# Cutting the temporary tiles of the gated linear attention path: in-place decay factors, in-place value transposes and outputs, gate product in place, and head normalisation queued earlier

A Trainium2 kernel in Tile, reviewed for correctness before it was run.

## The reference

~~~python
import jax
import jax.numpy as jnp
from jax import lax
import numpy as np
D_MODEL = 1024
BATCH = 1
SEQ = 1024
DEPTH = 1
DEC_BATCH = 8
DEC_SEQ = 1
PAST_LEN = 8192
PAGE_SIZE = 128
GLA_HEADS = 4
GLA_DK = D_MODEL // 8
GLA_DV = D_MODEL // 4
GLA_RANK = 16
GLA_GATE_NORM = 16.0
GLA_CHUNK = 32
SC_WIDTH = D_MODEL
SC_CONV_W = 3
RG_WIDTH = D_MODEL
RG_BLOCKS = 8
RG_BLOCK = RG_WIDTH // RG_BLOCKS
RG_CONV_W = 4
RG_C = 8.0
N_BRANCH = 3
RMS_EPS = 1e-6
IN_WIDTHS = (
    GLA_HEADS * GLA_DK,
    GLA_HEADS * GLA_DK,
    GLA_HEADS * GLA_DV,
    GLA_HEADS * GLA_DV,
    GLA_RANK,
    SC_WIDTH,
    SC_WIDTH,
    SC_WIDTH,
    SC_WIDTH,
    RG_WIDTH,
    RG_WIDTH,
    N_BRANCH * D_MODEL,
)
N_IN = sum(IN_WIDTHS)
kernel_name = 'hybrid_gla_shortconv_rglru_step'
def rms_norm(x, g):
    xf = x.astype(jnp.float32)
    y = xf * lax.rsqrt(jnp.mean(xf * xf, axis=-1, keepdims=True) + RMS_EPS)
    return (y * g.astype(jnp.float32)).astype(x.dtype)
def split_cols(z):
    offs = np.cumsum(np.array(IN_WIDTHS))[:-1].tolist()
    return jnp.split(z, offs, axis=-1)
def causal_dwconv(u, buf, w):
    W = w.shape[0]
    T = u.shape[1]
    full = jnp.concatenate([buf.astype(u.dtype), u], axis=1)
    y = full[:, 0:T] * w[0]
    for j in range(1, W):
        y = y + full[:, j:j + T] * w[j]
    return y, full[:, T:]
def gla_chunked(q, k, v, log_a, s0):
    B, T, H, _ = q.shape
    C = min(GLA_CHUNK, T)
    n = -(-T // C)
    pad = n * C - T
    def blocks(a):
        a = jnp.pad(a, ((0, 0), (0, pad), (0, 0), (0, 0)))
        return a.reshape(B, n, C, H, a.shape[-1]).transpose(1, 0, 3, 2, 4)
    qb, kb, vb = blocks(q), blocks(k), blocks(v)
    bb = jnp.cumsum(blocks(log_a), axis=3)
    causal = jnp.tril(jnp.ones((C, C), dtype=bool))
    def step(S, inp):
        qc, kc, vc, bc = inp
        qe = qc * jnp.exp(bc)
        ke = kc * jnp.exp(-bc)
        att = jnp.where(causal, jnp.einsum('bhtd,bhsd->bhts', qe, ke), 0.0)
        o = jnp.einsum('bhts,bhsv->bhtv', att, vc) + jnp.einsum('bhtd,bhdv->bhtv', qe, S)
        b_end = bc[:, :, -1:, :]
        kd = kc * jnp.exp(b_end - bc)
        S = jnp.exp(b_end[:, :, 0, :])[..., None] * S + jnp.einsum('bhsd,bhsv->bhdv', kd, vc)
        return S, o
    S, ob = lax.scan(step, s0, (qb, kb, vb, bb))
    o = ob.transpose(1, 0, 3, 2, 4).reshape(B, n * C, H, -1)[:, :T]
    return o, S
def rg_lru(xc, h0, w_a, b_a, w_x, b_x, lam):
    B, T, D = xc.shape
    xb = xc.reshape(B, T, RG_BLOCKS, RG_BLOCK)
    r = jax.nn.sigmoid(jnp.einsum('btni,nij->btnj', xb, w_a).reshape(B, T, D) + b_a)
    i = jax.nn.sigmoid(jnp.einsum('btni,nij->btnj', xb, w_x).reshape(B, T, D) + b_x)
    log_a = -RG_C * r.astype(jnp.float32) * jax.nn.softplus(-lam.astype(jnp.float32))
    a = jnp.exp(log_a)
    bterm = jnp.sqrt(-jnp.expm1(2.0 * log_a)) * (i * xc).astype(jnp.float32)
    bterm = bterm.at[:, 0].add(a[:, 0] * h0.astype(jnp.float32))
    def comb(left, right):
        a1, b1 = left
        a2, b2 = right
        return a1 * a2, a2 * b1 + b2
    _, h = lax.associative_scan(comb, (a, bterm), axis=1)
    return h, h[:, -1]
def mixer_block(x, c, s_gla, s_sc, s_rgc, s_rgh,
                w_ada, b_ada, norm_g, w_in, gla_w_a, gla_b_a, gla_ng, gla_wb,
                sc_cw, sc_wb, rg_cw, rg_cb, rg_wa, rg_ba, rg_wx, rg_bx, rg_lam, rg_wb,
                b_merge, w_out):
    B, T, _ = x.shape
    mod = jax.nn.silu(c) @ w_ada + b_ada
    shift, scale, gate = jnp.split(mod[:, None, :], 3, axis=-1)
    h = rms_norm(x, norm_g) * (1 + scale) + shift
    (zq, zk, zv, zg_gla, zlr, zb, zc, zh, zg_sc, zx, zg_rg, zm) = split_cols(h @ w_in)
    q = zq.reshape(B, T, GLA_HEADS, GLA_DK).astype(jnp.float32) * (GLA_DK ** -0.5)
    k = zk.reshape(B, T, GLA_HEADS, GLA_DK).astype(jnp.float32)
    v = zv.reshape(B, T, GLA_HEADS, GLA_DV).astype(jnp.float32)
    log_a = jax.nn.log_sigmoid((zlr @ gla_w_a + gla_b_a).astype(jnp.float32)) / GLA_GATE_NORM
    log_a = log_a.reshape(B, T, GLA_HEADS, GLA_DK)
    o, new_gla = gla_chunked(q, k, v, log_a, s_gla.astype(jnp.float32))
    o = rms_norm(o, gla_ng).reshape(B, T, GLA_HEADS * GLA_DV).astype(x.dtype)
    y_gla = (o * jax.nn.silu(zg_gla)) @ gla_wb
    uc, new_sc = causal_dwconv(zc * zh, s_sc, sc_cw)
    y_sc = (zb * uc * jax.nn.silu(zg_sc)) @ sc_wb
    xc, new_rgc = causal_dwconv(zx, s_rgc, rg_cw)
    xc = xc + rg_cb
    hr, new_rgh = rg_lru(xc, s_rgh, rg_wa, rg_ba, rg_wx, rg_bx, rg_lam)
    y_rg = (hr.astype(x.dtype) * jax.nn.silu(zg_rg)) @ rg_wb
    g1, g2, g3 = jnp.split(jax.nn.sigmoid(zm + b_merge), 3, axis=-1)
    out = (g1 * y_gla + g2 * y_sc + g3 * y_rg) @ w_out
    return (x + gate * out, new_gla.astype(s_gla.dtype), new_sc.astype(s_sc.dtype),
            new_rgc.astype(s_rgc.dtype), new_rgh.astype(s_rgh.dtype))
def trunk(x, c, s_gla, s_sc, s_rgc, s_rgh, final_gain, layer_params):
    n_gla, n_sc, n_rgc, n_rgh = [], [], [], []
    for l in range(DEPTH):
        x, g, sc, rc, rh = mixer_block(x, c, s_gla[l], s_sc[l], s_rgc[l], s_rgh[l],
                                       *[p[l] for p in layer_params])
        n_gla.append(g)
        n_sc.append(sc)
        n_rgc.append(rc)
        n_rgh.append(rh)
    return (rms_norm(x, final_gain), jnp.stack(n_gla), jnp.stack(n_sc),
            jnp.stack(n_rgc), jnp.stack(n_rgh))
def setup_inputs(seed: int = 0) -> dict:
    key = jax.random.key(seed)
    ks = jax.random.split(key, 32)
    f32 = jnp.float32
    def nrm(k, shape, s):
        return jax.random.normal(k, shape, f32) * s
    D = D_MODEL
    HDK = GLA_HEADS * GLA_DK
    HDV = GLA_HEADS * GLA_DV
    u = jax.random.uniform(ks[27], (DEPTH, RG_WIDTH), f32, 0.9, 0.999)
    s = u ** (1.0 / RG_C)
    rg_lambda = jnp.log(s) - jnp.log1p(-s)
    return {
        'x_prompt': nrm(ks[0], (BATCH, SEQ, D), 1.0),
        'x_sample': nrm(ks[1], (DEC_BATCH, DEC_SEQ, D), 1.0),
        'c_prompt': nrm(ks[2], (BATCH, D), 1.0),
        'c_sample': nrm(ks[3], (DEC_BATCH, D), 1.0),
        'state_gla': nrm(ks[4], (DEPTH, DEC_BATCH, GLA_HEADS, GLA_DK, GLA_DV), 0.5),
        'state_sc_conv': nrm(ks[5], (DEPTH, DEC_BATCH, SC_CONV_W - 1, SC_WIDTH), 1.0),
        'state_rg_conv': nrm(ks[6], (DEPTH, DEC_BATCH, RG_CONV_W - 1, RG_WIDTH), 1.0),
        'state_rg_h': nrm(ks[7], (DEPTH, DEC_BATCH, RG_WIDTH), 1.0),
        'w_ada': nrm(ks[8], (DEPTH, D, 3 * D), 0.5 * D ** -0.5),
        'b_ada': nrm(ks[9], (DEPTH, 3 * D), 0.02),
        'norm_gain': 1.0 + nrm(ks[10], (DEPTH, D), 0.02),
        'w_in': nrm(ks[11], (DEPTH, D, N_IN), D ** -0.5),
        'gla_w_alpha': nrm(ks[12], (DEPTH, GLA_RANK, HDK), GLA_RANK ** -0.5),
        'gla_b_alpha': nrm(ks[13], (DEPTH, HDK), 0.5),
        'gla_norm_gain': 1.0 + nrm(ks[14], (DEPTH, GLA_DV), 0.02),
        'gla_w_branch': nrm(ks[15], (DEPTH, HDV, D), HDV ** -0.5),
        'sc_conv_w': nrm(ks[16], (DEPTH, SC_CONV_W, SC_WIDTH), SC_CONV_W ** -0.5),
        'sc_w_branch': nrm(ks[17], (DEPTH, SC_WIDTH, D), SC_WIDTH ** -0.5),
        'rg_conv_w': nrm(ks[18], (DEPTH, RG_CONV_W, RG_WIDTH), RG_CONV_W ** -0.5),
        'rg_conv_b': nrm(ks[19], (DEPTH, RG_WIDTH), 0.02),
        'rg_w_a': nrm(ks[20], (DEPTH, RG_BLOCKS, RG_BLOCK, RG_BLOCK), RG_BLOCK ** -0.5),
        'rg_b_a': nrm(ks[21], (DEPTH, RG_WIDTH), 0.02),
        'rg_w_x': nrm(ks[22], (DEPTH, RG_BLOCKS, RG_BLOCK, RG_BLOCK), RG_BLOCK ** -0.5),
        'rg_b_x': nrm(ks[23], (DEPTH, RG_WIDTH), 0.02),
        'rg_lambda': rg_lambda,
        'rg_w_branch': nrm(ks[24], (DEPTH, RG_WIDTH, D), RG_WIDTH ** -0.5),
        'b_merge': nrm(ks[25], (DEPTH, N_BRANCH * D), 0.02),
        'w_out': nrm(ks[26], (DEPTH, D, D), D ** -0.5),
        'final_gain': 1.0 + nrm(ks[28], (D,), 0.02),
    }
def reference(x_prompt, x_sample, c_prompt, c_sample, state_gla, state_sc_conv, state_rg_conv,
              state_rg_h, w_ada, b_ada, norm_gain, w_in, gla_w_alpha, gla_b_alpha, gla_norm_gain,
              gla_w_branch, sc_conv_w, sc_w_branch, rg_conv_w, rg_conv_b, rg_w_a, rg_b_a, rg_w_x,
              rg_b_x, rg_lambda, rg_w_branch, b_merge, w_out, final_gain):
    layer_params = (w_ada, b_ada, norm_gain, w_in, gla_w_alpha, gla_b_alpha, gla_norm_gain,
                    gla_w_branch, sc_conv_w, sc_w_branch, rg_conv_w, rg_conv_b, rg_w_a, rg_b_a,
                    rg_w_x, rg_b_x, rg_lambda, rg_w_branch, b_merge, w_out)
    bp = x_prompt.shape[0]
    dt = x_prompt.dtype
    z_gla = jnp.zeros((DEPTH, bp, GLA_HEADS, GLA_DK, GLA_DV), dt)
    z_sc = jnp.zeros((DEPTH, bp, SC_CONV_W - 1, SC_WIDTH), dt)
    z_rgc = jnp.zeros((DEPTH, bp, RG_CONV_W - 1, RG_WIDTH), dt)
    z_rgh = jnp.zeros((DEPTH, bp, RG_WIDTH), dt)
    y_prompt, gla_p, sc_p, rgc_p, rgh_p = trunk(x_prompt, c_prompt, z_gla, z_sc, z_rgc, z_rgh,
                                                final_gain, layer_params)
    y_sample, gla_s, sc_s, rgc_s, rgh_s = trunk(x_sample, c_sample, state_gla, state_sc_conv,
                                                state_rg_conv, state_rg_h, final_gain, layer_params)
    return (y_prompt, y_sample, gla_p, sc_p, rgc_p, rgh_p, gla_s, sc_s, rgc_s, rgh_s)
_drawn_inputs = setup_inputs
def setup_inputs(seed=0):
    import zlib
    import numpy as np
    out = dict(_drawn_inputs(seed))
    spreads = {}
    factors = {'gla_norm_gain': 35.235, 'rg_b_a': 8.0, 'rg_b_x': 8.0, 'b_merge': 8.0, 'final_gain': 7.288}
    for name, (base, spread) in spreads.items():
        noise = np.random.default_rng([zlib.crc32(name.encode()), seed]).standard_normal(out[name].shape)
        drawn = base * np.exp(spread * noise) if base else spread * noise
        out[name] = jnp.asarray(drawn.astype(out[name].dtype))
    for name, factor in factors.items():
        out[name] = (out[name] * factor).astype(out[name].dtype)
    return out
~~~

## The kernel before

This version deadlocked:

~~~text
DeadlockException: Deadlock detected!
Tile rgw_7715 (needed by I-7716, InstDMACopy from kernel.py::741) is waiting for a slot of tag 'rgw' (without tag= or offset=, a tile's tag is its name) of pool 'small' (bufs=1); all of that tag's slots are held by rgw_6729.
Tile rgwh_6731 (needed by I-6733, InstActivation from kernel.py::128) is waiting for a slot of tag 'rgwh' (without tag= or offset=, a tile's tag is its name) of pool 'small' (bufs=1); all of that tag's slots are held by rgwh_5726.
Tile sl_2218 (needed by I-2220, InstTensorTensor from kernel.py::129) is waiting for a slot of tag 'tmp' of pool 'bigp' (bufs=11); all of that tag's slots are held by k_2034, la_2132, o0_1350, o1_1351, q_1930, s0_2212, sh_2217, sz_1775, sz_1808, vt0_2180, zst_688.
Tile ms_ps_2318 (needed by I-2319, InstMatmult from kernel.py::667) is waiting for a slot of tag 'gp' of pool 'gpp' (bufs=2); all of that tag's slots are held by ms_ps_2286, ms_ps_2298.
Tile m1_c_2387 (needed by I-2388, InstMatmult from kernel.py::278) is waiting for a slot of tag 'slot0' of pool 'slot_pool' (bufs=1); all of that tag's slots are held by v1_c_2110.
Tile gg1w1_h_2587 (needed by I-2589, InstActivation from kernel.py::128) is waiting for a slot of tag 'whi' of pool 'wz_pool' (bufs=5); all of that tag's slots are held by m1w1_h_2266, m1w3_h_2481, m1w4_h_2529, m1w6_h_2350, m1w7_h_2441.
[cut]
~~~

Parts that the change does not touch are left out, as marked.

~~~python
import numpy as np
import concourse.bass as bass
import concourse.tile as tile
from concourse import mybir
F32 = mybir.dt.float32
F32R = mybir.dt.float32r
U32 = mybir.dt.uint32
AF = mybir.ActivationFunctionType
OP = mybir.AluOpType
P = 128
D = 1024
KT = 8
T = 1024
NS = 8
TT = T + NS
HW = TT // 2
TH = T // 2
HS = NS // 2
CW = HW // 2
CH = 344
NC3 = 3
EPS = 1e-6
H = 4
DK = 128
DV = 256
NRES = 28
NTMP = 11
NSNAP = 5
WRAW, WSPL = 3, 5
AHEAD = 3
EX = (False, True, False, False)
ADA = ("res", "res", "res", "res")
FIRST_AFTER = (0, 2)
ORDER = (
# ... lines 35 to 37 left out
AFF_V = (0, 1, 2, 3)
POOL_J = (4, 5, 6, 7)
RG_IDLE = (6, 1)
CHAIN = (4, 3)
O_Q, O_V, O_GG, O_LR, O_B = 0, 1024, 2048, 3072, 3088
F_Q, F_K, F_V, F_GG, F_LR, F_B, F_C, F_H, F_GS, F_X, F_GR, F_M = (
    0, 4, 8, 16, 24, 25, 33, 41, 49, 57, 65, 73)
PCOLS = {}
# ... lines 46 to 53 left out
NPC = _pcol_layout()
# ... lines 55 to 61 left out
PAIRS = _pairs()
def build(tc, a):
    nc = tc.nc
    from contextlib import ExitStack
    with ExitStack() as ctx:
        const = ctx.enter_context(tc.tile_pool(name="const", bufs=1))
        bigp = ctx.enter_context(tc.tile_pool(name="bigp", bufs=2))
        small = ctx.enter_context(tc.tile_pool(name="small", bufs=2))
        dram = ctx.enter_context(tc.tile_pool(name="dram", bufs=1, space=bass.MemoryType.DRAM))
        gpp = ctx.enter_context(tc.tile_pool(name="gpp", bufs=2, space=bass.MemoryType.PSUM))
        zctx = ExitStack()
        wz_pool = zctx.enter_context(tc.tile_pool(name="wz_pool", bufs=2))
        slot_pool = zctx.enter_context(tc.tile_pool(name="slot_pool", bufs=1, space=bass.MemoryType.PSUM))
        def bt(tag, name, dt=F32):
            return bigp.tile([P, TT], dt, name=name, tag=tag, bufs={"res": NRES, "tmp": NTMP}[tag])
        def tmp(name, dt=F32):
            return bt("tmp", name, dt)
        def sm(shape, name, bufs=2, dt=F32):
            return small.tile(shape, dt, name=name, tag=name, bufs=bufs)
        def snap_tile(name):
            return bigp.tile([P, HW], F32, name=name, tag="snap", bufs=NSNAP)
        slot_n = [0]
        def slot(name):
            i = slot_n[0] % 3
            slot_n[0] += 1
            return slot_pool.tile([P, 2, 512], F32, name=name, tag=f"slot{i}", bufs=1)
        def gpt(name):
            return gpp.tile([P, 512], F32, name=name, tag="gp", bufs=2)
# ... lines 90 to 104 left out
        def ct(shape, name, dt=F32):
            return const.tile(shape, dt, name=name)
# ... lines 107 to 129 left out
        def wspl(name):
            return (wz_pool.tile([P, 512], F32R, name=name + "_h", tag="whi", bufs=WSPL),
                    wz_pool.tile([P, 512], F32R, name=name + "_l", tag="wlo", bufs=WSPL))
        def wraw(name):
            return wz_pool.tile([P, 1024], F32, name=name + "_r", tag="wraw", bufs=WRAW)
# ... lines 135 to 260 left out
        def group_rstd():
# ... lines 262 to 265 left out
            for s in range(2):
# ... lines 267 to 270 left out
                act.activation(c2(half(rstd, s)), pv(ps), AF.Copy)
        def product(ps, w, i, ks=range(4), first=True, last=True):
            whi, wlo = w
            for k in ks:
# ... lines 275 to 281 left out
        SEQ = (1, 2, 6, 5, 7, 3, 4)
        class Pair:
# ... lines 284 to 290 left out
            def prep(self, i):
                a11, a12 = self.r1[:, :512], self.r1[:, 512:]
                a21, a22 = self.r2[:, :512], self.r2[:, 512:]
                if i == 6:
                    self.s3 = wz_pool.tile([P, 512], F32, name=self.name + "s3", tag="s3", bufs=1)
# ... lines 296 to 302 left out
                split(src, *self.w[i])
            def snap(self, ps, name, scale=1.0):
                s = snap_tile(self.name + name)
                act.activation(c2(s), pv(ps), AF.Copy, scale=scale)
# ... lines 307 to 317 left out
            def post(self, i):
# ... lines 319 to 322 left out
                elif i == 2:
                    u.c11(self.b, self.s1)
                elif i == 6:
                    self.u2 = self.snap(self.c, "u2", sc)
# ... lines 327 to 334 left out
                elif i == 4:
                    u.c21(self.c)
        def add_ps(dst, ps, s, scale=None):
            if scale is None:
                vec.tensor_add(c2(dst), pv(ps), c2(s))
            else:
                vec.scalar_tensor_tensor(c2(dst), pv(ps), scale, c2(s), op0=OP.mult, op1=OP.add)
        def silu_half(dst, src, view):
            act.activation(view(dst), src, AF.Sigmoid)
            vec.tensor_mul(view(dst), src, view(dst))
        def flat(t):
            return t
# ... lines 347 to 349 left out
        def first_split(i):
            w = bt("res", "wlr", F32R)[:, :1024]
            act.activation(w, raws["lr"], AF.Copy)
            wl = w.rearrange("p (k m) -> p k m", k=KT)[:, :, 96:]
            vec.tensor_sub(wl, raws["lr"].rearrange("p (k m) -> p k m", k=KT)[:, :, 96:], wl.bitcast(F32))
            first["w"] = w
        def lr_mm(ps_of, k, i, start, stop):
            for n, x in enumerate(hop[i, k % 4]):
                for c in range(2):
                    pe.matmul(ps_of(c), first["w"][:, k * P:(k + 1) * P], x[:, c * CW:(c + 1) * CW],
                              start=(start and n == 0), stop=(stop and n == 1))
        pairs = []
        def first_mm(k):
            if k == 0:
                pairs[0].load()
                for i in (1, 2):
                    pairs[0].prep(i)
                first_ps.append(slot("lr_ps"))
            lr_mm(lambda c: first_ps[0][:, c, :CW], k, 1, k == 0, False)
            lr_mm(lambda c: first_ps[0][:, c, :CW], k + 4, 2, False, k == 3)
            for i in (1, 2):
                pairs[0].mm(i, ks=(k,), last=True) if k == 0 else product(
                    (pairs[0].c, pairs[0].b)[i - 1], pairs[0].w[i], i, ks=(k,), first=False)
        was = ct([P, 512], "was", F32R)
# ... lines 374 to 376 left out
        def alpha_split():
            act.activation(was, raws["was"], AF.Copy)
            vec.tensor_sub(was[64:96], raws["was"][64:96], was[64:96].bitcast(F32))
        us = [dram.tile([8, P, TT], F32, name=f"us{i}") for i in range(3)]
        gs = [dram.tile([8, P, TT], F32, name=f"gs{i}") for i in range(3)]
        pps = [dram.tile([8, P, TT], F32, name=f"pps{i}") for i in range(2)]
        vscr = [dram.tile([NS, DV], F32, name=f"vscr{i}") for i in range(H)]
# ... lines 384 to 410 left out
        for i in range(2):
            t = ct([P, P], f"att{i}")
            vec.memset(t, 0.0)
            att_b.append(t)
        def alpha_input(p0, pg):
            zst = tmp("zst", F32R)
            gp.memset(zst[64:128].bitcast(F32), 1.0)
            for lo, hi in ((0, 80), (96, 112)):
                act.activation(c2(half(zst, 0))[lo:hi], pv(p0)[lo:hi], AF.Copy)
                for c in range(2):
                    act.activation(c2(half(zst, 1))[lo:hi, c], pg[c][lo:hi, :CW], AF.Copy)
            vec.tensor_sub(c2(half(zst, 0))[32:64], pv(p0)[32:64], c2(half(zst, 0))[32:64].bitcast(F32))
            for c in range(2):
# ... lines 424 to 427 left out
        att_n = [0]
        heads = [dict() for _ in range(H)]
        class QK:
            scale = float(DK ** -0.5)
            def __init__(self, h):
                self.hd = heads[h]
            def c11(self, ps, s):
                self.hd["q"] = tmp("q")
                add_ps(half(self.hd["q"], 0), ps, s, self.scale)
            def c12(self, ps, s):
                add_ps(half(self.hd["q"], 1), ps, s, self.scale)
            def c22(self, u3, s5):
                self.hd["k"] = tmp("k")
                vec.tensor_add(half(self.hd["k"], 1), u3, s5)
            def c21(self, ps):
                act.activation(c2(half(self.hd["k"], 0)), pv(ps), AF.Copy)
        def alpha_steps(h):
            hd = heads[h]
            def alpha(c):
# ... lines 447 to 449 left out
                cs = slice(c * CH, (c + 1) * CH)
                pe.matmul(pa, was[:, h * P:(h + 1) * P], zst[0][:, cs], start=True, stop=True)
                vec.tensor_scalar(hd["b"][:, cs], pa, 0.0, None, op0=OP.min)
                vec.scalar_tensor_tensor(hd["ab"][:, cs], hd["b"][:, cs], 2.0, pa, op0=OP.mult, op1=OP.subtract)
            def decay():
                ab, b = hd["ab"], hd["b"]
                act.activation(ab, ab, AF.Exp)
                act.activation(ab, ab, AF.Ln, bias=one1)
                vec.tensor_sub(b, b, ab)
                hd["ela"] = ela = sm([P, NS], "ela")
                act.activation(hs(ela), smp(b), AF.Exp, scale=1.0 / 16)
                for g in range(8):
                    gsl = gcols(g)
                    vec.tensor_tensor_scan(b[:, gsl], ones_s, b[:, gsl], 0.0, op0=OP.mult, op1=OP.add)
            steps = [idle] * 4
            for c in range(NC3):
                steps.extend([lambda c=c: alpha(c), idle, idle])
            return steps + [decay]
        def gcols(g):
            o = HW * (g // 4) + P * (g % 4)
            return slice(o, o + P)
        def g128(t):
            return t.rearrange("p (g t) -> p g t", t=128)
        def g64(t):
            return t.rearrange("p (g t) -> p g t", t=64)
        def gla_half(h, i):
            hd = heads[h]
            q, k, b = (hd[n][:, i * HW:i * HW + TH] for n in ("q", "k", "b"))
            qk = tmp("qmkd")
            qm, kd = qk[:, :TH], qk[:, HW:HW + TH]
            tq = tmp("tq3")
            t, q3 = tq[:, :TH], tq[:, HW:HW + TH]
            kx = tmp("kx")
            b64, b128 = g64(b), g128(b)
            vec.tensor_sub(g64(t), b64, b64[:, :, 31:32].to_broadcast([P, 8, 64]))
            act.activation(qm, t, AF.Exp, scale=1.0 / 16)
            vec.tensor_mul(qm, qm, q)
            x = kx[:, :768].rearrange("p (g b t) -> p g b t", g=4, b=3)
            act.activation(x[:, :, 0:3:2], t.rearrange("p (g b t) -> p g b t", b=2, t=64), AF.Exp, scale=-1.0 / 16)
            vec.tensor_sub(x[:, :, 1], b128[:, :, 95:96].to_broadcast([P, 4, 64]), b128[:, :, :64])
            act.activation(x[:, :, 1], x[:, :, 1], AF.Exp, scale=1.0 / 16)
            k4 = g128(k)
            vec.tensor_mul(x[:, :, 0:2], x[:, :, 0:2], k4[:, :, :64].unsqueeze(2).to_broadcast([P, 4, 2, 64]))
            vec.tensor_mul(x[:, :, 2], x[:, :, 2], k4[:, :, 64:])
            vec.tensor_sub(g128(kd), b128[:, :, 127:128].to_broadcast([P, 4, 128]), b128)
            act.activation(kd, kd, AF.Exp, scale=1.0 / 16)
            vec.tensor_mul(kd, kd, k)
            act.activation(q3, b, AF.Exp, scale=1.0 / 16)
            eB = sm([P, 4], "eB")
            vec.tensor_copy(eB, g128(q3)[:, :, 127])
            vec.tensor_mul(q3, q3, q)
            hd[i] = dict(kx=kx, qm=qm, kd=kd, q3=q3, eB=eB)
        def gla_states(h):
            hd = heads[h]
            for n, src in (("qs", "q"), ("ks", "k")):
                hd[n] = sm([P, NS], n)
                vec.tensor_copy(hs(hd[n]), smp(hd[src]))
        class V:
            def __init__(self, h):
                self.h, self.hd = h, heads[h]
            def c11(self, ps, s):
                self.hd["vt"] = [tmp("vt0")]
                add_ps(half(self.hd["vt"][0], 0), ps, s)
            def c12(self, ps, s):
                add_ps(half(self.hd["vt"][0], 1), ps, s)
            def c22(self, u3, s5):
                self.hd["vt"].append(tmp("vt1"))
                vec.tensor_add(half(self.hd["vt"][1], 1), u3, s5)
            def c21(self, ps):
                act.activation(c2(half(self.hd["vt"][1], 0)), pv(ps), AF.Copy)
        def v_steps(h):
            hd = heads[h]
            steps = []
            def tr(g2, j):
                if j == 0:
                    hd["vps"] = gpt("vps")
                g, d = 2 * g2 + j // 2, j % 2
                pe.transpose(hd["vps"][:, j * P:(j + 1) * P], hd["vt"][d][:, gcols(g)], ident)
                if j == 3:
                    if g2 % 2 == 0:
                        hd.setdefault("v", []).append(tmp("v"))
                    act.activation(hd["v"][g2 // 2][:, (g2 % 2) * 512:(g2 % 2) * 512 + 512], hd["vps"], AF.Copy)
            def samples():
                vs = sm([P, 2, NS], "vs8", 1)
                for d in range(2):
                    vec.tensor_copy(hs(vs[:, d]), smp(hd["vt"][d]))
                ps = gpt("vsp")
                for d in range(2):
                    pe.matmul(ps[0:NS, d * P:(d + 1) * P], vs[:, d], ident, start=True, stop=True)
                vsm = sm([NS, DV], "vsm", 1)
                act.activation(vsm, ps[0:NS, :DV], AF.Copy)
                sp.dma_start(vscr[h], vsm)
            for g2 in range(4):
                for j in range(4):
                    steps.append(lambda g2=g2, j=j: tr(g2, j))
            return steps + [samples]
        def chain_steps(h):
            hd = heads[h]
            hd["o"], st = [], {}
            steps = []
            def vg(g):
                return hd["v"][g // 4][:, (g % 4) * DV:(g % 4 + 1) * DV]
            def sa(g):
                if g == 0:
                    hd["o"].extend([tmp("o0"), tmp("o1")])
                s = hd[g // 4]
                gl = g % 4
                pa = gpt("pa")
                for i in range(2):
                    o0 = gl * 192 + 64 * i
                    pe.matmul(pa[:, 64 * i:64 * i + 64], s["kx"][:, o0:o0 + P],
                              s["qm"][:, gl * P + 64 * i:gl * P + 64 * i + 64], start=True, stop=True)
                pe.transpose(pa[:, P:2 * P], s["kd"][:, gl * P:(gl + 1) * P], ident)
                att = att_b[att_n[0] % 2]
                att_n[0] += 1
                vec.copy_predicated(att, cmask, pa[:, :P])
                kdT = sm([P, P], "kdT", 3)
                act.activation(kdT, pa[:, P:2 * P], AF.Copy)
                st[g] = (att, kdT)
            def sb(g):
                s = hd[g // 4]
                gl = g % 4
                att, kdT = st.pop(g)
                po = gpt("po")
                S = st.get("S")
                for d in range(2):
                    ds = slice(d * P, (d + 1) * P)
                    if g:
                        pe.matmul(po[:, ds], S[:, ds], s["q3"][:, gl * P:(gl + 1) * P], start=True, stop=False)
                    pe.matmul(po[:, ds], vg(g)[:, ds], att, start=(g == 0), stop=True)
                pe.matmul(po[:, DV:2 * DV], kdT, vg(g), start=True, stop=True)
                for d in range(2):
                    act.activation(hd["o"][d][:, gcols(g)], po[:, d * P:(d + 1) * P], AF.Copy)
                Sn = sm([P, DV], "S", 2)
                if g:
                    vec.scalar_tensor_tensor(Sn, S, s["eB"][:, gl:gl + 1], po[:, DV:2 * DV], op0=OP.mult, op1=OP.add)
                else:
                    vec.tensor_copy(Sn, po[:, DV:2 * DV])
                st["S"] = Sn
            steps.append(lambda: sa(0))
            steps.extend([idle] * (CHAIN[0] + 1))
            for g in range(8):
                steps.append(lambda g=g: sb(g))
                if g < 7:
                    steps.append(lambda g=g: sa(g + 1))
                    steps.extend([idle] * CHAIN[0])
            steps.append(lambda: sp.dma_start(a["o_gla_p"][h], st["S"]))
            return steps
        def sample_steps(h):
            hd = heads[h]
            steps, sts = [], []
            def state(hf):
                if hf == 0:
                    hd["pos"] = gpt("pos")
                st = tmp("st")
                b4 = "p (b v) -> p b v"
                bs = slice(4 * hf, 4 * hf + 4)
                sp.dma_start(st[:, :1024].rearrange(b4, b=4), a["state_gla"][h][:, bs, :])
                vb = tmp("vb")
                src = vscr[h][bs, :]
                sp.dma_start(vb[:, :1024].rearrange(b4, b=4),
                             bass.AP(tensor=src.tensor, offset=src.offset, ap=[[0, P], [DV, 4], [1, DV]]))
                for i in range(4):
                    bb = 4 * hf + i
                    cs = slice(i * DV, (i + 1) * DV)
                    vec.tensor_scalar(vb[:, cs], vb[:, cs], hd["ks"][:, bb:bb + 1], None, op0=OP.mult)
                    vec.scalar_tensor_tensor(st[:, cs], st[:, cs], hd["ela"][:, bb:bb + 1], vb[:, cs],
                                             op0=OP.mult, op1=OP.add)
                sts.append(st)
                sp.dma_start(a["o_gla_s"][h][:, bs, :], st[:, :1024].rearrange(b4, b=4))
            def mm(bb, d):
                i = bb % 4
                pe.matmul(hd["pos"][:, d * NS + bb:d * NS + bb + 1],
                          sts[bb // 4][:, i * DV + d * P:i * DV + (d + 1) * P],
                          hd["qs"][:, bb:bb + 1], start=True, stop=True)
            def fin():
                for d in range(2):
                    vec.tensor_copy(smp(hd["o"][d]), hs(hd["pos"][:, d * NS:(d + 1) * NS]))
            for hf in range(2):
                steps.append(lambda hf=hf: state(hf))
                steps.extend([idle] * 10)
                for bb in range(4 * hf, 4 * hf + 4):
                    for d in range(2):
                        steps.append(lambda bb=bb, d=d: mm(bb, d))
            return steps + [fin]
        class GG:
            def __init__(self, h):
                self.hd = heads[h]
            def c11(self, ps, s):
                self.y = tmp("ggy")
                add_ps(half(self.y, 0), ps, s)
            def c12(self, ps, s):
                add_ps(half(self.y, 1), ps, s)
                sz = tmp("sz")
                act.activation(sz, self.y, AF.Sigmoid)
                vec.tensor_mul(sz, self.y, sz)
                self.hd["sz"] = [sz, self.s1]
            def c22(self, u3, s5):
                self.s1 = tmp("sz")
                vec.tensor_add(u3, u3, s5)
                silu_half(half(self.s1, 1), u3, flat)
            def c21(self, ps):
                silu_half(half(self.s1, 0), pv(ps), c2)
        def norm_steps(h):
            hd = heads[h]
            steps, st = [], {}
            def begin():
                s0, s1 = tmp("s0"), tmp("s1")
                act.activation(s0, hd["o"][0], AF.Square)
                act.activation(s1, hd["o"][1], AF.Square)
                vec.tensor_add(s0, s0, s1)
                st["s"] = s0
                st["hl"] = tmp("sh", F32R), tmp("sl", F32R)
                split(s0, *st["hl"])
            def ms(c):
                ps = gpt("ms_ps")[:, :CH]
                for i, s in enumerate(st["hl"]):
                    pe.matmul(ps, ones_v, s[:, c * CH:(c + 1) * CH], start=(i == 0), stop=(i == 1))
                act.activation(st["s"][:, c * CH:(c + 1) * CH], ps, AF.Sqrt, bias=epsc)
            def end():
                s = st["s"]
                vec.reciprocal(s, s)
                o, sz = hd["o"], hd["sz"]
                for d in range(2):
                    vec.tensor_mul(o[d], o[d], s)
                    vec.scalar_tensor_tensor(sz[d], o[d], col("gla_gain", d), sz[d], op0=OP.mult, op1=OP.mult)
                    sp.dma_start(us[0][2 * h + d], sz[d])
            steps.append(begin)
            steps.extend([idle] * 12)
            for c in range(NC3):
                steps.extend([lambda c=c: ms(c), idle])
            return steps + [end]
        sp8 = ct([P, 8], "sp8")
        nsp8 = ct([P, 8], "nsp8")
        def rg_consts():
# ... lines 685 to 687 left out
            vec.tensor_max(e, e, lam)
            act.activation(e, e, AF.Exp, scale=-1.0)
            vec.tensor_scalar(d, e, 2.0, None, op0=OP.add)
            vec.reciprocal(d, d)
# ... lines 692 to 710 left out
        scp = ct([P, 8, 2], "scp")
        def taps(out, src, w, n, st):
            for i in range(n - 2, -1, -1):
                s = n - 1 - i
                vec.scalar_tensor_tensor(hv(out)[:, :, s:TH], hv(src)[:, :, :TH - s], w(i), hv(out)[:, :, s:TH],
                                         op0=OP.mult, op1=OP.add)
                vec.scalar_tensor_tensor(out[:, HW:HW + s], src[:, TH - s:TH], w(i), out[:, HW:HW + s],
                                         op0=OP.mult, op1=OP.add)
            for i in range(n - 1):
                vec.scalar_tensor_tensor(smp(out), hs(st[:, i, :]), w(i), smp(out), op0=OP.mult, op1=OP.add)
        class RG:
            def __init__(self, n):
# ... lines 723 to 726 left out
            def c12(self, ps, s):
                n, xp = self.n, self.xp
                add_ps(half(xp, 1), ps, s)
                vec.tensor_copy(rcp[:, n, :], xp[:, HW + TH - 3:HW + TH])
                vec.tensor_copy(rcs[:, n, 0:2, :], rst[:, n, 1:3, :])
                vec.tensor_copy(hs(rcs[:, n, 2, :]), smp(xp))
# ... lines 733 to 744 left out
            def c22(self, u3, s5):
                self.sz = tmp("sz")
                vec.tensor_add(u3, u3, s5)
                silu_half(half(self.sz, 1), u3, flat)
            def c21(self, ps):
                silu_half(half(self.sz, 0), pv(ps), c2)
            def steps(self):
                def chunk(i, c):
                    if c == 0:
                        self.gate.append(tmp("rgt"))
                    ps = gpt("rgg")[:, :CH]
                    cs, ws = slice(c * CH, (c + 1) * CH), slice(i * P, (i + 1) * P)
                    (wh, wl), (xh, xl) = self.w, self.x
                    for ii, (m, x) in enumerate(((wh, xh), (wh, xl), (wl, xh))):
                        pe.matmul(ps, m[:, ws], x[:, cs], start=(ii == 0), stop=(ii == 2))
                    act.activation(self.gate[i][:, cs], ps, AF.Sigmoid, bias=col(("rg_ba", "rg_bx")[i], self.n))
                steps = [idle] * RG_IDLE[0]
                for i in range(2):
                    for c in range(NC3):
                        steps.extend([lambda i=i, c=c: chunk(i, c)] + [idle] * RG_IDLE[1])
                return steps + [self.rec]
            def rec(self):
                n, xc, (r, ig) = self.n, self.xc, self.gate
                aa = tmp("aa")
                act.activation(aa, r, AF.Exp, scale=nsp8[:, n:n + 1])
                act.activation(r, r, AF.Tanh, scale=sp8[:, n:n + 1])
                a2 = tmp("a2")
                act.activation(a2, aa, AF.Square)
# ... lines 773 to 776 left out
                for i in range(2):
                    ts = slice(i * HW, i * HW + TH)
                    vec.tensor_tensor_scan(a2[:, ts], aa[:, ts], a2[:, ts], a2[:, TH - 1:TH] if i else 0.0,
                                           op0=OP.mult, op1=OP.add)
                t8 = sm([P, NS], "t8")
                vec.tensor_mul(hs(t8), smp(aa), hs(rh0[:, n, :]))
                vec.tensor_add(smp(a2), smp(a2), hs(t8))
                vec.tensor_copy(rhp[:, n:n + 1], a2[:, HW + TH - 1:HW + TH])
                vec.tensor_copy(hs(rhs_[:, n, :]), smp(a2))
                vec.tensor_mul(a2, a2, self.sz)
                sp.dma_start(us[1][n], a2)
        sc_u = {}
        class SCch:
# ... lines 790 to 800 left out
            def c21(self, ps):
                n, ch = self.n, self.ch
                vec.tensor_mul(c2(half(ch, 0)), pv(ps), c2(half(self.cc, 0)))
                def cw(i):
                    return col("sc_w", 8 * i + n)
                vec.tensor_copy(scp[:, n, :], ch[:, HW + TH - 2:HW + TH])
                vec.tensor_copy(scs[:, n, 0, :], sst[:, n, 1, :])
                vec.tensor_copy(hs(scs[:, n, 1, :]), smp(ch))
# ... lines 809 to 811 left out
        class SCbs:
# ... lines 813 to 820 left out
            def c22(self, u3, s5):
                self.sz = tmp("sz")
                vec.tensor_add(u3, u3, s5)
                silu_half(half(self.sz, 1), u3, flat)
            def c21(self, ps):
                silu_half(half(self.sz, 0), pv(ps), c2)
                vec.tensor_mul(self.b, self.b, self.sz)
                sp.dma_start(us[2][self.n], self.b)
        where = {"qk": (lambda n: (F_Q + n, F_K + n), QK), "v": (lambda n: (F_V + 2 * n, F_V + 2 * n + 1), V),
                 "gg": (lambda n: (F_GG + 2 * n, F_GG + 2 * n + 1), GG), "m": (lambda n: (F_M + 2 * n, F_M + 2 * n + 1), Gates),
                 "rg": (lambda n: (F_X + n, F_GR + n), RG), "ch": (lambda n: (F_C + n, F_H + n), SCch),
                 "bs": (lambda n: (F_B + n, F_GS + n), SCbs)}
        for kind, n in PAIRS:
            f, cls = where[kind]
            pairs.append(Pair(*f(n), f"{kind}{n}", cls(n)))
        masks()
        steps = {"L": ada_load, "A": ada_first, "E": ada_end, "X": load_x, "S": square, "N": norm_x, "H": make_h,
                 "T": make_t, "F": first_mm, "W": first_load, "Y": alpha_load, "Z": alpha_split, "V": first_split,
                 "R": group_rstd}
        for step in ORDER.split():
            steps[step[0]](*(int(d) for d in step[1:]))
        for t, n in ((ident, "ident"), (cmask, "cmask"), (rst, "st_rgc"), (rh0, "st_rgh"), (sst, "st_sc")):
            sp.dma_start(t, a[n])
        pg = [gpt("lr_pg") for _ in range(2)]
        for k in range(4):
            lr_mm(lambda c: pg[c][:, :CW], k, 1, k == 0, False)
            lr_mm(lambda c: pg[c][:, :CW], k, 5, False, False)
            lr_mm(lambda c: pg[c][:, :CW], k + 4, 3, False, k == 3)
        zst.append(alpha_input(first_ps[0], pg))
        def after(kind, n):
            if kind == "qk":
                gla_states(n)
                fill.extend(alpha_steps(n))
                if n:
                    fill.extend(norm_steps(n - 1))
            elif kind == "v":
                fill.append(lambda: gla_half(n, 0))
                fill.extend(v_steps(n))
                fill.append(lambda: gla_half(n, 1))
                fill.extend(chain_steps(n))
            elif kind == "m" and n < H:
                fill.extend(sample_steps(n))
            elif kind == "gg":
                if n == H - 1:
                    fill.extend(norm_steps(n))
            elif kind == "rg":
                fill.extend(pairs[PAIRS.index((kind, n))].use.steps())
        ops = [(p, i) for p in pairs for i in SEQ]
        loaded = {0}
        def prep(q):
            if q < len(ops):
                p, i = ops[q]
                if i not in p.w:
                    p.prep(i)
        def load(n):
            if n < len(pairs) and n not in loaded:
                loaded.add(n)
                pairs[n].load()
        rg_consts()
        for q, (p, i) in enumerate(ops):
            n = q // 7
            if q % 7 == 0:
                load(n + 1)
            for d in range(1, AHEAD + 1):
                prep(q + d)
            if n or i not in (1, 2):
                p.mm(i)
            p.post(i)
            if q % 7 == 6:
                after(*PAIRS[n])
        while fill:
            fill.pop(0)()
        for t, name in ((rcs, "o_rgc_s"), (rcp, "o_rgc_p"), (rhs_, "o_rgh_s"), (rhp, "o_rgh_p"),
                        (scs, "o_sc_s"), (scp, "o_sc_p")):
            sp.dma_start(a[name], t)
        zctx.close()
        wpool = ctx.enter_context(tc.tile_pool(name="wpool", bufs=2))
        mmp = ctx.enter_context(tc.tile_pool(name="mmp", bufs=2, space=bass.MemoryType.PSUM))
# ... lines 899 to 902 left out
        def mmt(name):
            return mmp.tile([P, NC3, 512], F32, name=name, tag="mm", bufs=2)
        def load_w(src, name, tag=None):
            raw = wpool.tile([P, 1024], F32, name=name + "_r", tag="wraw", bufs=2)
            sp.dma_start(raw, src)
            if tag:
                hi, lo = (bt(tag, name + x, F32R)[:, :1024] for x in ("_h", "_l"))
            else:
                hi = wpool.tile([P, 1024], F32R, name=name + "_h", tag="whi", bufs=3)
                lo = wpool.tile([P, 1024], F32R, name=name + "_l", tag="wlo", bufs=2)
            split(raw, hi, lo)
            return hi, lo
        def proj(src, xhi, xlo, name):
            whi, wlo = load_w(src, name)
            ps = mmt(name + "_ps")
            for k in range(KT):
                ks = slice(k * P, (k + 1) * P)
                for i, (m, x) in enumerate(((whi, xhi[k]), (whi, xlo[k]), (wlo, xhi[k]))):
                    for c in range(NC3):
                        pe.matmul(ps[:, c, :CH], m[:, ks], x[:, c * CH:(c + 1) * CH],
                                  start=(k == 0 and i == 0), stop=(k == KT - 1 and i == 2))
                        tick()
# ... lines 925 to 929 left out
        def ada_g(blk, done):
            st, steps = {}, []
            def begin():
                ada_st[blk] = gpt("ada")
            def load(t):
                st[t] = load_w(a["w_ada"][blk, t], f"ada{blk}_{t}")
            steps.append(begin)
            for t in range(4):
                steps.append(lambda t=t: load(t))
                steps.extend([idle] * (4 if t else 16))
                for kk in range(2):
                    for i in range(2):
                        steps.append(lambda t=t, kk=kk, i=i: ada_mm(blk, t, st[t], i, kk))
            steps.append(lambda: ada_evac(blk, 20))
            for i in range(4):
                steps.append(lambda i=i: ada_tr(blk, 20, i))
            steps.append(lambda: done(ada_pt(blk)))
            return steps
        for i in range(2):
            fill.extend(ada_g(4 + i, lambda pt, i=i: mod_g(i, pt)))
        def load_u(br, k, tag):
            t = tmp("ul")
# ... lines 952 to 957 left out
        for br in range(3):
            nxt = []
            for j in range(8):
# ... lines 961 to 968 left out
                if br < 2:
                    sp.dma_start(pps[br][j], g)
                    nxt.append(load_u(br + 1, j, "tmp" if br == 0 and j >= 6 else "res"))
                else:
                    tag = "res" if j < 6 else "tmp"
                    mh, ml = bt(tag, f"mhi{j}", F32R), bt(tag, f"mlo{j}", F32R)
                    split(g, mh, ml)
                    mhi.append(mh)
                    mlo.append(ml)
            u = nxt
        wo = []
        for f in range(8):
            wo.append(load_w(a["wo"][f], f"wo{f}", "res" if f >= 2 else None))
        def part(ci):
            if ci == 2:
                return lambda t: t[..., :P], 2 * P, 2 * P
            c0 = (HW + P, P)[ci]
            return lambda t: t[..., c0:c0 + 388], 388, 384
        for ci in range(3):
# ... lines 988 to 992 left out
            def own(t):
                return hv2(t) if ci == 2 else t
            def hv2(t):
                return t.rearrange("p (h n) -> p h n", h=2)
            acc = tmp("facc")
            yp = []
            for f in range(8):
                ps = gpt("wo_pg") if f % 2 else mmt("wo_ps")[:, 0]
                o = ps[:, :w]
                whi, wlo = wo[f]
                for k in range(KT):
                    ks = slice(k * P, (k + 1) * P)
                    for i, (m, x) in enumerate(((whi, mhi[k]), (whi, mlo[k]), (wlo, mhi[k]))):
                        pe.matmul(own(o), m[:, ks], view(x), start=(k == 0 and i == 0), stop=(k == KT - 1 and i == 2))
                if f % 2 == 0:
                    yt = tmp("yt")[:, :2 * w].rearrange("p (f t) -> p f t", f=2)
                    for ff in range(2):
                        sp.dma_start(own(yt[:, ff]), view(a["x"][f + ff]))
                    yp.append(yt)
                y = yt[:, f % 2]
                vec.scalar_tensor_tensor(y[:, :wp], o[:, :wp], modG[:, f, 0:1], y[:, :wp], op0=OP.mult, op1=OP.add)
# ... lines 1014 to 1042 left out
COLS = np.r_[0:TH, T:T + HS, TH:T, T + HS:TT]
def _fm(v):
    return v.reshape(-1, P).T
def pack(inp):
# ... lines 1047 to 1063 left out
    i = np.arange(P)
    def st(s):
        n = s.shape[2]
        return s[0].transpose(2, 1, 0).reshape(8, P, n, NS).transpose(1, 0, 2, 3)
# ... lines 1068 to 1095 left out
OUTS = {
# ... lines 1097 to 1115 left out
def kernel(**inputs):
# ... lines 1117 to 1121 left out
    for n, v in arrays.items():
        aps[n] = nc.dram_tensor(n, v.shape, mybir.dt.from_np(v.dtype), kind="ExternalInput").ap()
    for n, s in OUTS.items():
        aps[n] = nc.dram_tensor(n, s, F32, kind="ExternalOutput").ap()
# ... lines 1126 to 1130 left out
~~~

## The change

The previous version ran out of `tmp` slots while head 0's normalisation overlapped head 1's projections. This version writes the decayed factors `q3` and `kd` into the q and k tiles and the exponential of b into the b tile. It transposes v back into its own tiles, writes the chain output over the consumed v blocks, and keeps the gate product in `ggy`. `norm_steps(n)` is queued right after pair `gg` n, so a finished head's tiles are freed before the next head needs them, with `NTMP = 11` unchanged.

~~~diff
--- before.py
+++ after.py
@@ -473,33 +473,34 @@
         def g64(t):
             return t.rearrange("p (g t) -> p g t", t=64)
         def gla_half(h, i):
             hd = heads[h]
-            q, k, b = (hd[n][:, i * HW:i * HW + TH] for n in ("q", "k", "b"))
-            qk = tmp("qmkd")
-            qm, kd = qk[:, :TH], qk[:, HW:HW + TH]
-            tq = tmp("tq3")
-            t, q3 = tq[:, :TH], tq[:, HW:HW + TH]
+            if i == 0:
+                hd["qm"] = tmp("qm")
+            q, k, b, qm = (hd[n][:, i * HW:i * HW + TH] for n in ("q", "k", "b", "qm"))
+            t = hd["b"][:, :TH] if i else hd["qm"][:, HW:HW + TH]
             kx = tmp("kx")
             b64, b128 = g64(b), g128(b)
-            vec.tensor_sub(g64(t), b64, b64[:, :, 31:32].to_broadcast([P, 8, 64]))
-            act.activation(qm, t, AF.Exp, scale=1.0 / 16)
+            x = kx[:, :768].rearrange("p (g b t) -> p g b t", g=4, b=3)
+            x02 = x[:, :, 0:3:2]
+            vec.tensor_sub(x02, b64.rearrange("p (g b) t -> p g b t", b=2),
+                           b64[:, :, 31:32].rearrange("p (g b) t -> p g b t", b=2).to_broadcast([P, 4, 2, 64]))
+            act.activation(qm.rearrange("p (g b t) -> p g b t", g=4, b=2), x02, AF.Exp, scale=1.0 / 16)
             vec.tensor_mul(qm, qm, q)
-            x = kx[:, :768].rearrange("p (g b t) -> p g b t", g=4, b=3)
-            act.activation(x[:, :, 0:3:2], t.rearrange("p (g b t) -> p g b t", b=2, t=64), AF.Exp, scale=-1.0 / 16)
+            act.activation(x02, x02, AF.Exp, scale=-1.0 / 16)
             vec.tensor_sub(x[:, :, 1], b128[:, :, 95:96].to_broadcast([P, 4, 64]), b128[:, :, :64])
             act.activation(x[:, :, 1], x[:, :, 1], AF.Exp, scale=1.0 / 16)
             k4 = g128(k)
             vec.tensor_mul(x[:, :, 0:2], x[:, :, 0:2], k4[:, :, :64].unsqueeze(2).to_broadcast([P, 4, 2, 64]))
             vec.tensor_mul(x[:, :, 2], x[:, :, 2], k4[:, :, 64:])
-            vec.tensor_sub(g128(kd), b128[:, :, 127:128].to_broadcast([P, 4, 128]), b128)
-            act.activation(kd, kd, AF.Exp, scale=1.0 / 16)
-            vec.tensor_mul(kd, kd, k)
-            act.activation(q3, b, AF.Exp, scale=1.0 / 16)
+            vec.tensor_sub(g128(t), b128[:, :, 127:128].to_broadcast([P, 4, 128]), b128)
+            act.activation(t, t, AF.Exp, scale=1.0 / 16)
+            vec.tensor_mul(k, t, k)
+            act.activation(b, b, AF.Exp, scale=1.0 / 16)
             eB = sm([P, 4], "eB")
-            vec.tensor_copy(eB, g128(q3)[:, :, 127])
-            vec.tensor_mul(q3, q3, q)
-            hd[i] = dict(kx=kx, qm=qm, kd=kd, q3=q3, eB=eB)
+            vec.tensor_copy(eB, b128[:, :, 127])
+            vec.tensor_mul(q, b, q)
+            hd[i] = dict(kx=kx, qm=qm, kd=k, q3=q, eB=eB)
         def gla_states(h):
             hd = heads[h]
             for n, src in (("qs", "q"), ("ks", "k")):
                 hd[n] = sm([P, NS], n)
@@ -525,11 +526,12 @@
                     hd["vps"] = gpt("vps")
                 g, d = 2 * g2 + j // 2, j % 2
                 pe.transpose(hd["vps"][:, j * P:(j + 1) * P], hd["vt"][d][:, gcols(g)], ident)
                 if j == 3:
-                    if g2 % 2 == 0:
-                        hd.setdefault("v", []).append(tmp("v"))
-                    act.activation(hd["v"][g2 // 2][:, (g2 % 2) * 512:(g2 % 2) * 512 + 512], hd["vps"], AF.Copy)
+                    src = hd["vps"].rearrange("p (g d t) -> p g d t", g=2, d=2)
+                    o = gcols(2 * g2).start
+                    for dd in range(2):
+                        act.activation(hd["vt"][dd][:, o:o + DV].rearrange("p (g t) -> p g t", g=2), src[:, :, dd], AF.Copy)
             def samples():
                 vs = sm([P, 2, NS], "vs8", 1)
                 for d in range(2):
                     vec.tensor_copy(hs(vs[:, d]), smp(hd["vt"][d]))
@@ -541,18 +543,14 @@
                 sp.dma_start(vscr[h], vsm)
             for g2 in range(4):
                 for j in range(4):
                     steps.append(lambda g2=g2, j=j: tr(g2, j))
-            return steps + [samples]
+            return [samples] + steps
         def chain_steps(h):
             hd = heads[h]
-            hd["o"], st = [], {}
+            hd["o"], st = hd["vt"], {}
             steps = []
-            def vg(g):
-                return hd["v"][g // 4][:, (g % 4) * DV:(g % 4 + 1) * DV]
             def sa(g):
-                if g == 0:
-                    hd["o"].extend([tmp("o0"), tmp("o1")])
                 s = hd[g // 4]
                 gl = g % 4
                 pa = gpt("pa")
                 for i in range(2):
@@ -575,10 +573,11 @@
                 for d in range(2):
                     ds = slice(d * P, (d + 1) * P)
                     if g:
                         pe.matmul(po[:, ds], S[:, ds], s["q3"][:, gl * P:(gl + 1) * P], start=True, stop=False)
-                    pe.matmul(po[:, ds], vg(g)[:, ds], att, start=(g == 0), stop=True)
-                pe.matmul(po[:, DV:2 * DV], kdT, vg(g), start=True, stop=True)
+                    pe.matmul(po[:, ds], hd["vt"][d][:, gcols(g)], att, start=(g == 0), stop=True)
+                for d in range(2):
+                    pe.matmul(po[:, DV + d * P:DV + (d + 1) * P], kdT, hd["vt"][d][:, gcols(g)], start=True, stop=True)
                 for d in range(2):
                     act.activation(hd["o"][d][:, gcols(g)], po[:, d * P:(d + 1) * P], AF.Copy)
                 Sn = sm([P, DV], "S", 2)
                 if g:
@@ -641,10 +640,10 @@
             def c12(self, ps, s):
                 add_ps(half(self.y, 1), ps, s)
                 sz = tmp("sz")
                 act.activation(sz, self.y, AF.Sigmoid)
-                vec.tensor_mul(sz, self.y, sz)
-                self.hd["sz"] = [sz, self.s1]
+                vec.tensor_mul(self.y, self.y, sz)
+                self.hd["sz"] = [self.y, self.s1]
             def c22(self, u3, s5):
                 self.s1 = tmp("sz")
                 vec.tensor_add(u3, u3, s5)
                 silu_half(half(self.s1, 1), u3, flat)
@@ -850,20 +849,17 @@
         def after(kind, n):
             if kind == "qk":
                 gla_states(n)
                 fill.extend(alpha_steps(n))
-                if n:
-                    fill.extend(norm_steps(n - 1))
             elif kind == "v":
                 fill.append(lambda: gla_half(n, 0))
                 fill.extend(v_steps(n))
                 fill.append(lambda: gla_half(n, 1))
                 fill.extend(chain_steps(n))
             elif kind == "m" and n < H:
                 fill.extend(sample_steps(n))
             elif kind == "gg":
-                if n == H - 1:
-                    fill.extend(norm_steps(n))
+                fill.extend(norm_steps(n))
             elif kind == "rg":
                 fill.extend(pairs[PAIRS.index((kind, n))].use.steps())
         ops = [(p, i) for p in pairs for i in SEQ]
         loaded = {0}
~~~

## The check

The check is the build for the chip, then a run in the instruction-level simulator with its race detector on. The run must end, and the outputs must be finite and agree with the reference within bounds. The ways it can end:

A. it passes
B. a data race: two accesses to the same memory (SBUF, PSUM or DRAM) that nothing orders, a PSUM bank conflict among them
C. a semaphore race: a wait that different increments can meet, or an increment or clear that is not ordered with a wait and can change what the wait sees
D. deadlock or hang: instructions wait on each other for ever, whether the build finds the cycle, the simulator stops, or the run times out
E. NaN or inf turns up in an output or on the way
F. wrong values: finite, but they differ from the reference by more than the check allows
G. a read of memory that was never written or still holds another tile's data, or an access out of bounds
H. the build refuses the kernel: no space, an operand or instruction that the hardware rules do not allow, or a check of the builder such as low-precision accumulation
I. the chip stops the program with an error

## The review, before the run

**Slots of `tmp` (11), the greatest risk.** The ids in the old deadlock fit 24 matmuls per product and one fill step per four matmuls, about 42 steps per pair, in the order qk, v, m, gg. A head's fill is 14 (alpha), 69 (v), 39 (samples) and 20 (norm).
- m pair: zst, q, k, b, vt0, vt1 (6), then kx0 and qm (8). One gate tile and kx1 bring it to 10. b is freed after the second `gla_half`, so a second gate tile again makes 10.
- gg pair: zst, q, k, vt0, vt1, qm, kx1 and ggy make 8. The chain ends near step 27 and frees q, k, qm and kx1. Sample tiles and the two `sz` tiles then stay at 8 or below.
- next qk pair: 24 sample steps remain, so `begin` runs near step 25. zst, vt0, vt1, ggy, sz, q make 6; s0 and s1 make 8; s1 dies; sh and sl make 9; k makes 10.
- norm ends at step 2 of the next v pair, before that head's alpha. Even if it slipped past the new vt0, the count would be 11.
- after gg3: seven norm tiles meet the next pair's tiles, perhaps reaching 11. After `begin`, norm allocates no more `tmp`, so `ms` and `end` can run and release.

The old failure was a twelfth tile inside `begin`; that cannot recur here. The Gates class and part of RG are hidden, so those counts are estimates.

**PSUM `gp` (2 buffers).** Fill is FIFO: vsp, vps, pa/po, pos and ms_ps follow each other. `pos` is released at `fin`, before norm's `ms`. Safe.

**`gla_half` in place.** `x02` holds b minus its reference, feeds `qm = exp(+)`, then becomes `exp(-)` in place; the old values result. `vec.tensor_mul(qm, qm, q)` comes before `vec.tensor_mul(q, b, q)`. Both kx products read k before `vec.tensor_mul(k, t, k)`. `eB` is copied after b becomes its exponential. In half 0, `t` is columns 516:1028 of qm, which half 1 writes later. In half 1, `t` is b's first half, already consumed. Tile orders these same-tile hazards. `gla_states` and `ela` took the sample columns earlier. The unwritten qm columns are never read.

**v in place.** vps column block j is (g, d) = (j//2, j%2), matching `"p (g d t) -> p g d t"`. Groups 2·g2 and 2·g2+1 lie in one half, so `o:o + DV` is contiguous. All four transposes precede the two evacuations through vps.

**Chain.** Output and state matmuls both read `hd["vt"][d][:, gcols(g)]` before the activation writes o there, and block g is not needed again. `hd["o"], st = hd["vt"], {}` runs after c11 and c22 built the list. `samples` copies its columns before `fin` overwrites them. Eight groups plus `fin` cover all 1032 columns read by norm.

**State product in two matmuls.** Each uses start=True in the same bank. The Trainium skill's PSUM page says this clears written-bits over the bank but keeps data. Every accumulation is complete before the next start, so nothing is lost.

**GG and norm order.** c22 sets `self.s1` before c12 uses it. The chain, `fin` and norm stay in FIFO order for each head.

**Operand shapes.** `x02` as output needs three free dimensions (4, 2, 64). The old broadcast k operand already needed as many. The new broadcast splits 8 into (4, 2) with step 0 last. Dtypes stay fp32.

**Numerics.** The formulas are unchanged. The split-product path has not been shown to reach a comparison in the preceding deadlocked version, so some value risk remains.

**Least trusted place:** the `tmp` count while the m pair overlaps both `gla_half` calls, and the pair after gg3, where hidden classes add tiles. By count it fits, with reordering as a reserve.

Chances: A 0.75, B 0.03, C 0.01, D 0.08, E 0.01, F 0.05, G 0.03, H 0.03, I 0.01.

Forecast: A.

## The result

The version passed the check. It also gave the right result on a Trainium2 chip.

## Why

**What the old deadlock shows.** Eleven `tmp` tiles that come before `sl_2218` in code order still hold their slots:
- `zst`;
- head 0's `o0`, `o1` and two `sz`;
- head 1's `q`, `k`, `la` and `vt0`;
- the norm's own `s0` and `sh`.

`sl` needed a twelfth slot of `NTMP = 11`. Head 0's `o` and `sz` could be freed only by norm's `end`, and `s0` and `sh` only by `ms` and `end`, all of which need `sl`. Head 1's `la`, `q` and `k` have later readers in `gla_half`, whose new tiles stand behind `sl` in the tag's order. `vt0` and `zst` also have later readers, in steps queued behind the norm. That closes the cycle.

**Why slots no longer run out there.** The old code put `norm_steps(n - 1)` behind `alpha_steps(n)`, so the next head's `la` was already held. Now `fill.extend(norm_steps(n))` runs at `gg` n, ahead of the next `alpha_steps`, and `fill.pop(0)` keeps that order. At `sl` the count is `zst`, `vt0`, `vt1`, `ggy`, `sz`, `s0`, `sh`, `sl`, which is 8. The next head's q and k make 10, and its `vt0` would make 11.

A further tile before `sl` would again be too many. That none comes depends on how often fill steps are taken, which the printed lines do not fix. The pass shows that the order fits.

**Fewer tiles per head.** Two `qmkd`, two `tq3`, two `v` and two `o` tiles went, and one `qm` came. The GG change keeps the count: `ggy` survives instead of one `sz`.

**Decay factors in place.** `vec.tensor_mul(k, t, k)` comes after both products that read `k4`. `vec.tensor_mul(q, b, q)` comes after `vec.tensor_mul(qm, qm, q)`. `eB` is copied after `act.activation(b, b, AF.Exp, scale=1.0 / 16)`. Tile keeps such same-tile accesses in code order. Moving the `k` overwrite above the kx products would have put the wrong decay into the attention scores. Such a slip gives wrong values and no race.

**Scratch `t`.** In half 0 it is the second half of `qm`, which half 1 fills only later. In half 1 it is b's first half, already folded into q and `eB`. Using b's first half during half 0 would have destroyed live data.

**v and o in one tile.** Each block is transposed into `vps` before it is overwritten, and `"p (g d t) -> p g d t"` matches j = 2·(group) + d. In `sb`, the output and state matmuls read `hd["vt"][d][:, gcols(g)]` before `act.activation(hd["o"][d][:, gcols(g)], ...)` writes it. With that activation above the state matmuls, the state would have been built from outputs.

**Shared bank in `po`.** The Trainium skill's PSUM page says that a starting matmul clears written-bits, not data, over the bank. Each `po[:, ds]` pair finishes before the next `start=True`, so no open sum loses its bits. Starting both d groups before accumulating either would have broken this.

**Not settled.** The tile cuts and the norm move were not run apart, so which of them was needed is open. Peak use of `tmp` was not shown, and lines of Gates and RG are left out.

## On a chip

This version also gave the right result on a Trainium2 chip, which closes the question for that run. In general a simulator pass leaves the chip's activation accuracy open: the Trainium skill's ScalarE page gives up to 165 ULP of error measured for exp, and this kernel's decay factors come from `AF.Exp`. How closely the simulator follows those tables rests on nothing shown.

## The review in hindsight

The forecast of A was right. Two steps decided it: counting `tmp` with the norm ahead of the next head's alpha, and reading each in-place overwrite against its last reader.

One sentence is too strong: "The old failure was a twelfth tile inside `begin`; that cannot recur here." The queue order rules out the next head's `la`. It does not by itself rule out the next head's `vt0` and `vt1`, which come from the projection stream. With both, the count at `sl` would be 12. The bound leaned on the estimate of about 42 fill steps per pair, taken from instruction numbers. The review marked its counts as estimates elsewhere, but not in that sentence.

## What to carry to other kernels

When a deadlock names a tag's holders, sort them by which later step frees each one, then check whether a queue puts that step behind an allocation of the same tag. Moving the freeing work earlier in the queue, or reusing dead tiles, can help without more buffers. When tiles are reused in place, list every reader of the old contents and check that each stands above the overwrite: a framework that keeps code order will order the wrong code just as faithfully.
